# A change to a kernel

A Trainium2 kernel in raw Bass. Each change is traced through the code before it is run; then its result is given, and at the end why.

## The inputs

From the reference program:

~~~python
D_MODEL = 1024
BATCH = 1
SEQ = 256
DEPTH = 2
CHUNK = 64
Q_BLOCK = 128
ROPE_THETA = 500000.0
NORM_EPS = 1e-6
NEG_INF = -1e30
N_EVEN = (DEPTH + 1) // 2
N_ODD = DEPTH // 2
H_A = 8
Q_LORA = 256
KV_LORA = 128
NOPE_A = 64
ROPE_A = 32
V_A = 64
H_B = 8
DH_B = 64
ROT_B = DH_B // 4
H_IDX = 8
D_IDX = 32
ROT_IDX = D_IDX // 4
TOPK_MAX = 256
EVEN_SPLIT_SIZES = (Q_LORA, KV_LORA, ROPE_A, H_B * DH_B, H_B * DH_B, H_B * DH_B, H_IDX * D_IDX, D_IDX, H_IDX)
IN_EVEN = sum(EVEN_SPLIT_SIZES)
MIX_EVEN = H_A * V_A + H_B * DH_B
H_C = 8
DH_C = 64
ROT_C = DH_C // 4
IN_ODD = 3 * H_C * 2 * DH_C
MIX_ODD = H_C * 2 * DH_C
D_FF = 2816
N_EXP = 8
TOP_E = 2
D_FF_E = 3584
kernel_name = 'hybrid_mla_dsa_diffattn_moe_streaming'
_drawn_inputs = setup_inputs
def setup_inputs(seed: int = 0) -> dict:
    key = jax.random.key(seed)
    keys = jax.random.split(key, 32)
    kl = [keys[i] for i in range(32)]
    f32 = jnp.float32
    def w(i, shape, fan_in):
        return jax.random.normal(kl[i], shape, f32) * fan_in ** -0.5
    def gain(i, shape):
        return 1.0 + 0.02 * jax.random.normal(kl[i], shape, f32)
    E, O = N_EVEN, N_ODD
    return {
        'x': jax.random.normal(kl[0], (BATCH, SEQ, D_MODEL), f32),
        'ev_norm_mix': gain(1, (E, D_MODEL)),
        'ev_w_in': w(2, (E, D_MODEL, IN_EVEN), D_MODEL),
        'ev_g_q_lat': gain(3, (E, Q_LORA)),
        'ev_w_uq': w(4, (E, Q_LORA, H_A * (NOPE_A + ROPE_A)), Q_LORA),
        'ev_g_kv_lat': gain(5, (E, KV_LORA)),
        'ev_w_ukv': w(6, (E, KV_LORA, H_A * (NOPE_A + V_A)), KV_LORA),
        'ev_g_idx_k': gain(7, (E, D_IDX)),
        'ev_w_out': w(8, (E, MIX_EVEN, D_MODEL), MIX_EVEN),
        'ev_norm_ffn': gain(9, (E, D_MODEL)),
        'ev_w_gate': w(10, (E, D_MODEL, D_FF), D_MODEL),
        'ev_w_up': w(11, (E, D_MODEL, D_FF), D_MODEL),
        'ev_w_down': w(12, (E, D_FF, D_MODEL), D_FF),
        'od_norm_mix': gain(13, (O, D_MODEL)),
        'od_w_qkv': w(14, (O, D_MODEL, IN_ODD), D_MODEL),
        'od_lambda_q1': 0.1 * jax.random.normal(kl[15], (O, DH_C), f32),
        'od_lambda_k1': 0.1 * jax.random.normal(kl[16], (O, DH_C), f32),
        'od_lambda_q2': 0.1 * jax.random.normal(kl[17], (O, DH_C), f32),
        'od_lambda_k2': 0.1 * jax.random.normal(kl[18], (O, DH_C), f32),
        'od_g_sub': gain(19, (O, 2 * DH_C)),
        'od_w_out': w(20, (O, MIX_ODD, D_MODEL), MIX_ODD),
        'od_norm_ffn': gain(21, (O, D_MODEL)),
        'od_w_router': w(22, (O, D_MODEL, N_EXP), D_MODEL),
        'od_w_gate_e': w(23, (O, N_EXP, D_MODEL, D_FF_E), D_MODEL),
        'od_w_up_e': w(24, (O, N_EXP, D_MODEL, D_FF_E), D_MODEL),
        'od_w_down_e': w(25, (O, N_EXP, D_FF_E, D_MODEL), D_FF_E),
        'final_norm': gain(26, (D_MODEL,)),
    }
def setup_inputs(seed=0):
    import zlib
    import numpy as np
    out = dict(_drawn_inputs(seed))
    spreads = {}
    factors = {'ev_g_q_lat': 3.838,
     'od_norm_mix': 2.691,
     'final_norm': 22.131,
     'od_lambda_k1': 3.233,
     'od_lambda_k2': 5.143,
     'od_g_sub': 3.308,
     'od_norm_ffn': 3.071}
    for name, (base, spread) in spreads.items():
        noise = np.random.default_rng([zlib.crc32(name.encode()), seed]).standard_normal(out[name].shape)
        drawn = base * np.exp(spread * noise) if base else spread * noise
        out[name] = __import__('jax').numpy.asarray(drawn.astype(out[name].dtype))
    for name, factor in factors.items():
        out[name] = (out[name] * factor).astype(out[name].dtype)
    return out
~~~

## The kernel

This version passes the check below. Parts that the changes do not touch are left out, as marked.

~~~python
import math
from contextlib import ExitStack
import concourse.bass as bass
from concourse import mybir
ALU = mybir.AluOpType
ACT = mybir.ActivationFunctionType
AX = mybir.AxisListType
F32 = mybir.dt.float32
F32R = mybir.dt.float32r
I32 = mybir.dt.int32
U32 = mybir.dt.uint32
P = 128
S, D = 256, 1024
T = S // P
KC = D // P
EPS = 1e-6
# ... lines 17 to 19 left out
H = 8
NOPE, ROPE_A, V_A = 64, 32, 64
DH = 64
Q_LORA, KV_LORA = 256, 128
D_IDX = 32
D_FF, D_FF_E, N_EXP = 2816, 3584, 8
IN_EVEN = 2248
C_Q, C_KV, K_ROPE, Q_B, K_B, V_B, Q_I, K_I, W_I = 0, 256, 384, 416, 928, 1440, 1952, 2208, 2240
# ... lines 28 to 30 left out
IN_COLS = [(C_Q, Q_B), (Q_I, IN_EVEN), (Q_B, K_B), (K_B, V_B), (V_B, Q_I)]
LAMBDA_INIT = 0.8 - 0.6 * math.exp(-0.3)
RAW, HL = 7, 3
TW = 2048
# ... lines 35 to 37 left out
FFN_STEPS = 6
# ... lines 39 to 48 left out
LAST = N_EXP - 1
FILL_FFN, FILL_QKV, FILL_MOE = 8, 24, 40
QKV_COLS = [0, 1024, 2048, 512, 1536, 2560]
# ... lines 52 to 54 left out
G_MIX0, G_QL, G_KV, G_FFN0, G_MIX1, G_SUB, G_FFN1, N_GAINS = 0, 8, 10, 11, 19, 27, 28, 36
K_ID, K_IOTA, K_TRI, K_HID, K_E, N_CONST = 0, 128, 256, 384, 768, 776
# ... lines 57 to 75 left out
def trunk(nc, a):
    x_in, consts_in, rope_in, out = a["x"], a["consts"], a["rope"], a["out"]
    with ExitStack() as ctx:
        base = 16512
        limit = 229368
        def at(name, offset, shape, dt=F32):
            return nc.alloc_sbuf_tensor_at(name, shape, dt, offset=offset).ap()
        top = [base]
# ... lines 84 to 91 left out
        def sem(name):
            return ctx.enter_context(nc.semaphore(name))
        raw, _ = sb("raw", [P, RAW, TW])
        w_hi, _ = sb("w_hi", [P, HL, TW], F32R)
        w_lo, _ = sb("w_lo", [P, HL, TW], F32R)
        x, _ = sb("x_sb", [P, T, D])
        xt_hi, xt_at = sb("xt_hi", [P, KC, S], F32R)
        xt_lo, _ = sb("xt_lo", [P, KC, S], F32R)
        z, z_at = sb("z", [P, T, ZW])
        qa, qa_at = sb("qa", [P, T, H, NOPE + ROPE_A])
        ka, ka_at = sb("ka", [P, T, H, NOPE + ROPE_A])
        qk_t, qk_at = sb("qk_t", [P, 2, KC, S])
# ... lines 104 to 106 left out
        pt, _ = sb("pt", [P, 2, 2, P])
        cst, _ = sb("cst", [P, N_CONST])
        rope, _ = sb("rope_sb", [P, T, N_ROT])
        key_mask, _ = sb("key_mask", [P, T, S])
        gains, _ = sb("gains", [P, N_GAINS])
        stat, _ = sb("stat", [P, 96])
        sums, _ = sb("sums", [P, 64])
        peak, _ = sb("peak", [P, 4, 2])
        recip, _ = sb("recip", [P, 8])
        top8, _ = sb("top8", [P, 8])
        over, _ = sb("over", [P, 5], I32)
        rows, _ = sb("rows", [P, 4 * T], U32)
        slot_rows = nc.dram_tensor("slot_rows", [SLOTS, D], F32, kind="Internal").ap()
        ix_b1 = [at("ix_b1_0", ka_at, [P, 512]), at("ix_b1_1", ka_at + 4096, [P, 512])]
        xn = at("xn", z_at + 16384, [P, T, D])
# ... lines 122 to 128 left out
        ob_lo = at("ob_lo", qk_at + 4096, [P, 4, S], F32R)
        rope_tmp = at("rope_tmp", ka_at + 2048, [P, 2, 2 * T * H * DH // 8])
        oc_hi = at("oc_hi", qa_at, [P, 4, S], F32R)
        oc_lo = at("oc_lo", qa_at + 4096, [P, 4, S], F32R)
        last_hi = at("last_hi", z_at + 16384, [P, 2, S], F32R)
        last_lo = at("last_lo", z_at + 18432, [P, 2, S], F32R)
# ... lines 135 to 142 stand in the diff
        zeros = at("zeros", qa_at, [P, D])
        gain_row = at("gain_row", idx_at, [P, D])
        y_hi = at("y_hi", qa_at, [P, D], F32R)
        y_lo = at("y_lo", qa_at + 4096, [P, D], F32R)
        sel = at("sel", qa_at + 8192, [P, T, P], F32R)
        sel_t = at("sel_t", qa_at + 9216, [P, S], F32R)
# ... lines 149 to 153 left out
        top_i = at("top_i", pr_at + 4864, [P, T, 8], U32)
        over_s = at("over_s", sc_at + 1024, [P, 144])
        wr = at("wr", pr_at + 4096, [P, KC, N_EXP])
        wr_hi = at("wr_hi", pr_at + 4352, [P, KC, N_EXP], F32R)
        wr_lo = at("wr_lo", pr_at + 4608, [P, KC, N_EXP], F32R)
# ... lines 159 to 163 left out
        ident = cst[:, K_ID:K_ID + P]
        iota = cst[:, K_IOTA:K_IOTA + P]
        tri = cst[:, K_TRI:K_TRI + P]
        iota_e = cst[:, K_E:K_E + 8]
        ones, _ = sb("ones", [P, P])
        ones_r, _ = sb("ones_r", [P, P], F32R)
        tri_r, _ = sb("tri_r", [P, P], F32R)
        iota_1, _ = sb("iota_1", [P, P])
        chose_r, _ = sb("chose_r", [P, T, 8], F32R)
        hidden = [cst[:, K_HID:K_HID + P], cst[:, K_HID + P:K_HID + P + S]]
        B = [nc.alloc_psum_tensor(f"bank{i}", [P, 512], F32).ap() for i in range(8)]
# ... lines 175 to 185 left out
        squares = sem("squares")
        var_ready = sem("var_ready")
        root_ready = sem("root_ready")
        src_ready = sem("src_ready")
        fill_t = sem("fill_t")
        fill_hi = sem("fill_hi")
        fill_lo = sem("fill_lo")
        inv_ready = sem("inv_ready")
# ... lines 194 to 202 left out
        x_added = sem("x_added")
# ... lines 204 to 224 left out
        lam_exp = sem("lam_exp")
        f_silu = sem("f_silu")
        f_h = sem("f_h")
        f_t = sem("f_t")
# ... lines 229 to 243 stand in the diff
        y_out = sem("y_out")
        y_stored = sem("y_stored")
        y_rows_known = sem("y_rows_known")
        y_got_landed = sem("y_got_landed")
# ... lines 248 to 255 left out
        gathered = sem("gathered")
        xg_hi_ready = sem("xg_hi_ready")
        xg_lo_ready = sem("xg_lo_ready")
# ... lines 259 to 267 left out
        gain_row_landed = sem("gain_row_landed")
        rows_scaled = sem("rows_scaled")
# ... lines 270 to 282 left out
        def pre_tiles():
            t = []
            def in_tile(q, half):
                c0, c1 = IN_COLS[q]
# ... lines 287 to 366 left out
        def _(act):
            act.dma_start(cst[:, :], consts_in).then_inc(cst_landed, 16)
            act.dma_start(gain_rows[G_MIX0:G_MIX0 + 8, :], a["ev_norm_mix"][0].rearrange("(c p) -> c p", p=P)).then_inc(mix_landed, 16)
            def hi_part(i, size=None):
# ... lines 371 to 374 left out
                act.activation(w_hi[:, i % HL, 0:size], raw[:, i % RAW, 0:size], ACT.Copy).then_inc(hi_ready, 1)
            def hi_piece(i, c):
# ... lines 377 to 380 left out
                part = act.activation(w_hi[:, i % HL, n * c:n * c + n], raw[:, i % RAW, n * c:n * c + n], ACT.Copy)
                if c == 3:
                    part.then_inc(hi_ready, 1)
# ... lines 384 to 391 left out
                        hi_piece(tile, 2 * (i - first) + 1)
            def job_hi(j, i):
                g = T_MOE + i
                act.wait_ge(raw_landed[g % RAW], j * (16 * JOB // RAW) + 16 * (g // RAW + 1))
# ... lines 396 to 403 stand in the diff
                       .then_inc(squares, 1)
                    counts["squares"] += 1
            def root(c0, n):
                counts["var"] += 1
                act.wait_ge(var_ready, counts["var"])
                act.activation(stat[:, c0:c0 + n], stat[:, c0:c0 + n], ACT.Sqrt).then_inc(root_ready, 1)
            filled = [0, 0]
            def fill(gain, banks=4, per=2):
                for g in range(banks):
                    filled[1] += 1
                    act.wait_ge(fill_t, filled[1])
                    for c in range(per * g, min(per * g + per, per * banks)):
                        if gain is None:
                            scale = 1.0
                        else:
                            if gain(c) is None:
                                continue
                            scale = gains[:, gain(c):gain(c) + 1]
                        act.activation(xt_hi[:, c, :], B[4 + g][:, (c % per) * S:(c % per + 1) * S], ACT.Copy, scale=scale)\
                           .then_inc(fill_hi, 1)
                        filled[0] += 1
            def qkv_unit(k):
                c0 = QKV_COLS[k]
                act.wait_ge(tile_used, T_QKV + 2 * k + 2)
                act.activation(z[:, 0, c0:c0 + 512], B[2 * (k % 2)][:, :], ACT.Copy, scale=stat[:, 4:5]).then_inc(unit_out[11 + k], 1)
            def in_unit(q):
# ... lines 430 to 437 stand in the diff
                        act.activation(xt_hi[:, c, b * P:b * P + P], B[block_bank(b, k)][:, (c % 4) * P:(c % 4 + 1) * P], ACT.Copy,
                                       scale=gains[:, gain(c):gain(c) + 1]).then_inc(fill_hi, 1)
            def fill_o(layer, half, b):
                dst = (xt_hi, ob_hi, oc_hi, ob_hi)[2 * layer + half]
                act.wait_ge(o_t, 4 * layer + 2 * half + b + 1)
                act.activation(dst[:, 0:4, b * P:b * P + P], B[o_bank(half, b)].rearrange("p (c t) -> p c t", c=4), ACT.Copy,
                               scale=gains[:, G_SUB:G_SUB + 1] if layer else 1.0).then_inc(o_filled_hi, 1)
# ... lines 445 to 452 left out
            act.wait_ge(inv_ready, 1)
# ... lines 454 to 456 left out
            for k in range(2):
                act.wait_ge(lat_t, k + 1)
                for c in range(2 * k, min(2 * k + 2, 3)):
                    act.activation(lat_hi[:, c, :], B[4 + k][:, (c % 2) * S:(c % 2 + 1) * S], ACT.Copy,
                                   scale=gains[:, G_QL + c:G_QL + c + 1]).then_inc(lat_filled_hi, 1)
            hi_part(5)
            def latent_squares(k, c0, n):
                for b in range(T):
                    act.wait_ge(squares, counts["squares"])
                    act.activation(junk[:, 0:n], z[:, b, c0:c0 + n], ACT.Square, scale=n ** -0.5,
                                   accum_out=stat[:, 8 + 2 * k + b:9 + 2 * k + b]).then_inc(squares, 1)
# ... lines 468 to 476 left out
            act.wait_ge(inv_ready, 2)
            act.wait_ge(tile_used, T_UQ + 1)
            q0 = qa[:, 0].rearrange("p h d -> p (h d)")
            act.activation(q0[:, 0:512], B[6][:, 0:512], ACT.Copy, scale=stat[:, 8:9]).then_inc(unit_out[5], 1)
            act.activation(q0[:, 512:768], B[4][:, 0:256], ACT.Copy, scale=stat[:, 8:9]).then_inc(unit_out[6], 1)
            hi_part(7)
            act.wait_ge(tile_used, T_UKV + 1)
            for q in range(2):
# ... lines 485 to 487 left out
                act.activation(z[:, 0, V_MLA + 256 * q:V_MLA + 256 * q + 256].rearrange("p (h d) -> p h d", h=4),
                               src[:, :, NOPE:], ACT.Copy, scale=stat[:, 10:11]).then_inc(unit_out[7 + q], 1)
# ... lines 490 to 587 left out
            for n in range(FFN_STEPS + 1):
# ... lines 589 to 602 left out
                if d:
                    c = 4 if n < FFN_STEPS else 2
                    for b in range(T):
                        act.wait_ge(f_t, 2 * (n - 1) + b + 1)
                        dst, bank = (ht_hi, B[4]) if n < FFN_STEPS else (last_hi, B[4 - b])
                        act.activation(dst[:, 0:c, b * P:b * P + P], bank[:, 0:c * P].rearrange("p (c t) -> p c t", c=c),
                                       ACT.Copy).then_inc(f_thi, 1)
# ... lines 610 to 621 left out
            act.wait_ge(inv_ready, 4)
# ... lines 623 to 642 left out
            def beside_second(i):
                if i == 1:
                    qkv_unit(5)
                elif i == 3:
                    fill_o(1, 0, 0)
                elif i == 6:
                    fill_o(1, 0, 1)
                hi_halves(i, [(T_OUT1 + 1, 1), (T_OUT1 + 2, 4)])
            attend_odd(1, beside_second)
            root(HEAD_MS + 8, 4)
# ... lines 653 to 682 stand in the diff
                for k in range(2):
                    act.wait_ge(gathered, j * 2 + 2 + k + 1)
                    act.activation(xg_hi[:, 4 * k:4 * k + 4, :], B[1 + 2 * k].rearrange("p (c t) -> p c t", c=4), ACT.Copy)\
                       .then_inc(xg_hi_ready, 1)
            def job(j, last=False):
                for n in range(E_STEPS + 1):
# ... lines 689 to 710 left out
                    if last and n == 1:
                        act.wait_ge(y_stored, j * 16 + 16)
                        act.activation(stat[:, 92:93], ones[:, 0:1], ACT.Copy).then_inc(rows_all_stored, 1)
                    if last and n == 4:
                        act.wait_ge(sel_turned, 1)
                        act.activation(sel_t[:, :], B[7][:, 0:S], ACT.Copy).then_inc(sel_t_ready, 1)
            def leave(j):
                act.wait_ge(y_stored, j * 16 + 16)
                for i in range(AHEAD):
                    if i:
                        act.wait_ge(tile_used, j * JOB + T_MOE + JOB - 2 + i)
                        act.activation(y[:, 512 * (i - 1):512 * i], B[4 + i][:, :], ACT.Copy).then_inc(y_out, 1)
# ... lines 723 to 733 left out
            for k in range(2):
                act.wait_ge(tile_used, end * JOB + T_MOE + JOB - 1 + k)
                act.activation(y_hi[:, 512 * k:512 * k + 512], B[5 + k][:, :], ACT.Copy).then_inc(y_hi_ready, 1)
            for k in range(4):
                b, half = k % 2, k // 2
                act.wait_ge(added, k + 1)
                if half:
                    act.wait_ge(squares, counts["squares"] - 1)
                act.activation(junk[:, 512 * b:512 * b + 512], x[:, b, 512 * half:512 * half + 512], ACT.Square, scale=1.0 / 32,
# ... lines 743 to 749 stand in the diff
        def _(pool):
            gain_names = [("ev_g_q_lat", G_QL, 2), ("ev_g_kv_lat", G_KV, 1),
                    ("ev_norm_ffn", G_FFN0, 8), ("od_norm_mix", G_MIX1, 8), ("od_g_sub", G_SUB, 1),
                    ("od_norm_ffn", G_FFN1, 8)]
# ... lines 754 to 765 left out
            def rotate(qk, n):
# ... lines 767 to 778 left out
                pool.tensor_tensor(x2, x2, t1, ALU.add).then_inc(qk_roped, 1)
            rotate(z[:, :, Q_B:V_B].rearrange("p b (n d) -> p b n d", n=2 * H), 2 * H)
            pool.wait_ge(x_added, 1)
# ... lines 782 to 786 left out
            def rotate_unit(k):
                c0 = QKV_COLS[k]
# ... lines 789 to 792 left out
            rotate_unit(3)
            rotate_unit(4)
            pool.wait_ge(o_out, 8)
            pool.dma_start(wr[:, :, :], a["od_w_router"][0].rearrange("(c p) e -> p c e", p=P)).then_inc(late_landed, 16)
# ... lines 797 to 802 stand in the diff
            for b in range(T):
                for k in range(2):
                    pool.indirect_dma_start(slot_rows, bass.IndirectOffsetOnAxis(ap=rows[:, 2 * b + k:2 * b + k + 1], axis=0), xn[:, b], None)\
                        .then_inc(rows_sent, 16)
# ... lines 807 to 812 left out
        def _(dve):
            steps = [0]
            def link(ins):
                steps[0] += 1
                ins.then_inc(v_step, 1)
                dve.wait_ge(v_step, steps[0])
            def lo_part(i):
                size = size_of[i]
                dve.wait_ge(hi_ready, i + 1)
                dve.tensor_tensor(w_lo[:, i % HL, 0:size], raw[:, i % RAW, 0:size], w_hi[:, i % HL, 0:size].bitcast(F32),
                                  ALU.subtract).then_inc(lo_ready, 1)
            def lo_piece(i, c):
# ... lines 825 to 827 left out
                part = dve.tensor_tensor(w_lo[:, i % HL, n * c:n * c + n], raw[:, i % RAW, n * c:n * c + n],
                                         w_hi[:, i % HL, n * c:n * c + n].bitcast(F32), ALU.subtract)
                if c == 3:
                    part.then_inc(lo_ready, 1)
# ... lines 832 to 840 left out
            def job_lo(j, i):
                g = T_MOE + i
                dve.wait_ge(hi_ready, j * JOB + g + 1)
                dve.tensor_tensor(w_lo[:, g % HL, :], raw[:, g % RAW, :], w_hi[:, g % HL, :].bitcast(F32), ALU.subtract)\
                   .then_inc(lo_ready, 1)
            counts = {"squares": 0, "root": 0, "chunks": 0, "inverse": 0}
            def inverse_root(c0, n, squared, scale=1.0):
                counts["squares"] += squared
                dve.wait_ge(squares, counts["squares"])
                dve.tensor_scalar(stat[:, c0:c0 + n], stat[:, c0:c0 + n], scale, EPS, ALU.mult, ALU.add).then_inc(var_ready, 1)
                counts["root"] += 1
                dve.wait_ge(root_ready, counts["root"])
                dve.reciprocal(stat[:, c0:c0 + n], stat[:, c0:c0 + n]).then_inc(inv_ready, 1)
                counts["inverse"] += 1
                dve.wait_ge(inv_ready, counts["inverse"])
            def fill(gain, banks=4, chunks=8):
                for g in range(banks):
                    mine = [c for c in (2 * g, 2 * g + 1) if c < chunks]
                    counts["chunks"] += len(mine)
                    dve.wait_ge(fill_hi, counts["chunks"])
                    for c in mine:
                        scale = 1.0 if gain is None else gains[:, gain(c):gain(c) + 1]
                        dve.scalar_tensor_tensor(xt_lo[:, c, :], B[4 + g][:, (c % 2) * S:(c % 2 + 1) * S], scale,
                                                 xt_hi[:, c, :].bitcast(F32), ALU.mult, ALU.subtract).then_inc(fill_lo, 1)
            def qkv_unit(k):
                c0 = QKV_COLS[k]
                dve.wait_ge(tile_used, T_QKV + 2 * k + 2)
                dve.tensor_scalar(z[:, 1, c0:c0 + 512], B[2 * (k % 2) + 1][:, :], stat[:, 5:6], None, ALU.mult)\
                   .then_inc(unit_out[11 + k], 1)
            def in_unit(q):
                c0, c1 = IN_COLS[q]
                dve.wait_ge(tile_used, IN_TILES[q][1] + 1)
                dve.tensor_scalar(z[:, 1, c0:c1], B[2 * (q % 2) + 1][:, 0:c1 - c0], stat[:, 1:2], None, ALU.mult)\
# ... lines 874 to 882 stand in the diff
            def fill_o(layer, half, b):
                hi, dst = ((xt_hi, xt_lo), (ob_hi, ob_lo), (oc_hi, oc_lo), (ob_hi, ob_lo))[2 * layer + half]
                hi, dst = hi[:, 0:4, b * P:b * P + P].bitcast(F32), dst[:, 0:4, b * P:b * P + P]
                src = B[o_bank(half, b)].rearrange("p (c t) -> p c t", c=4)
                dve.wait_ge(o_filled_hi, 4 * layer + 2 * half + b + 1)
                if layer:
# ... lines 889 to 896 stand in the diff
                        dve.wait_ge(tile_used, (T_OUT0, T_OUT1)[layer] + 2 + q + 1)
                    part = x[:, b, 512 * q:512 * q + 512]
                    dve.tensor_tensor(part, B[2 * q + b][:, :], part, ALU.add).then_inc(x_added, 1)
            def rotate(v, n, f, col):
# ... lines 901 to 905 left out
                tmp = (sc[:, 2, 0:size], sc[:, 2, S:S + size]) if size <= S else (sc[:, 0, 0:size], sc[:, 1, 0:size])
# ... lines 907 to 931 left out
            for k in range(2):
                dve.wait_ge(lat_filled_hi, 2 + k)
                for c in range(2 * k, min(2 * k + 2, 3)):
                    dve.scalar_tensor_tensor(lat_lo[:, c, :], B[4 + k][:, (c % 2) * S:(c % 2 + 1) * S],
# ... lines 936 to 941 stand in the diff
            dve.wait_ge(unit_out[0], 2)
            rotate(z[:, :, K_ROPE:Q_B].rearrange("p b (n d) -> p b n d", n=1), 1, ROPE_A // 2, R_16)
            in_unit(1)
            lo_part(5)
            inverse_root(8, 6, 6)
# ... lines 947 to 976 left out
            def index_sum(k):
# ... lines 978 to 980 left out
                for s in range(2):
# ... lines 982 to 985 left out
                    dve.scalar_tensor_tensor(key_mask[:, b, 0:nk], src, z[:, b, W_I + h:W_I + h + 1],
                                             key_mask[:, b, 0:nk] if r or s else hidden[b], ALU.mult, ALU.add).then_inc(ix_sum, 1)
# ... lines 988 to 1126 left out
            def attend_odd(half, beside):
                for i in range(H + 3):
# ... lines 1129 to 1150 left out
                    if i in (6, 10):
# ... lines 1152 to 1156 left out
                        for h in range(4):
                            part = o[:, 2 * DH * h:2 * DH * h + 2 * DH]
                            one = dve.tensor_tensor_reduce(z[:, g % 2, D + 2 * DH * h:D + 2 * DH * h + 2 * DH], part, part, 1.0 / (2 * DH), 0.0,
                                                           ALU.mult, ALU.add, stat[:, HEAD_MS + 4 * g + h:HEAD_MS + 4 * g + h + 1])
                        link(one)
            def head_norm(g0, n):
# ... lines 1163 to 1165 left out
                dve.tensor_tensor(mean, mean, recip[:, 0:4 * n], ALU.add).then_inc(var_ready, 1)
                counts["root"] += 1
                dve.wait_ge(root_ready, counts["root"])
                dve.reciprocal(mean, mean).then_inc(inv_ready, 1)
                counts["inverse"] += 1
                dve.wait_ge(inv_ready, counts["inverse"])
# ... lines 1172 to 1190 left out
            def beside_second(i):
# ... lines 1192 to 1195 left out
                elif i == 7:
                    fill_o(1, 0, 1)
                lo_halves(i, [(T_OUT1 + 1, 3), (T_OUT1 + 2, 6)])
                if i == 9:
                    head_norm(2, 1)
            attend_odd(1, beside_second)
# ... lines 1202 to 1221 stand in the diff
                    dve.wait_ge(xg_hi_ready, j * 2 + 2 + k + 1)
                    e = dve.tensor_tensor(xg_lo[:, 4 * k:4 * k + 4, :], B[1 + 2 * k].rearrange("p (c t) -> p c t", c=4),
                                          xg_hi[:, 4 * k:4 * k + 4, :].bitcast(F32), ALU.subtract)
                e.then_inc(xg_lo_ready, 1)
            def small(c, n=16):
                return moe_s[:, c:c + n]
            def pair(c):
                return small(c).rearrange("p (b e) -> p b e", b=T)
            lg, top, gap, pick = pair(0), pair(16), small(32, 2), small(40, 4).rearrange("p (b k) -> p b k", b=T)
# ... lines 1231 to 1252 stand in the diff
                link(dve.scalar_tensor_tensor(spot[:, b, 0:1], B[6 + b][:, 0:1], 1.0, chose[:, b, 0:1], ALU.add, ALU.mult))
# ... lines 1254 to 1263 stand in the diff
            dve.tensor_copy(over[:, 0:1], cum[:, 7:8]).then_inc(routed, 1)
            for b in range(T):
# ... lines 1266 to 1275 stand in the diff
                one = dve.tensor_scalar(this[:, o], rank, float(o + 1), None, ALU.is_equal)
            link(one)
            link(dve.tensor_tensor(over_e, this, iota_e.unsqueeze(1).to_broadcast([P, MAX_OVER, 8]), ALU.mult))
            dve.memset(number[:, MAX_OVER:MAX_OVER + 1], 0.0)
            dve.tensor_reduce(number[:, 0:MAX_OVER], over_e, AX.X, ALU.add)
            link(dve.tensor_scalar(last_at[:, 0:MAX_OVER + 1], iota[:, 0:MAX_OVER + 1], cum[:, 7:8], float(LAST), ALU.is_equal, ALU.mult))
            dve.tensor_tensor(over[:, 1:MAX_OVER + 2], number[:, 0:MAX_OVER + 1], last_at[:, 0:MAX_OVER + 1], ALU.add).then_inc(routed, 1)
# ... lines 1283 to 1291 left out
            for b in range(T):
                one = dve.scalar_tensor_tensor(moved_of[:, b], spot[:, b], float(P), moved, ALU.is_gt, ALU.mult)
# ... lines 1294 to 1319 left out
            def select_last():
                for b in range(T):
                    one = dve.tensor_scalar(sel[:, b, :], iota_1, spot[:, b, LAST:N_EXP], None, ALU.is_equal)
                one.then_inc(sel_ready, 1)
# ... lines 1324 to 1371 left out
            def add_scattered(k):
# ... lines 1373 to 1375 left out
                dve.scalar_tensor_tensor(part, B[SCATTER_BANKS[k]][:, :], gate_7[:, b:b + 1], part, ALU.mult, ALU.add).then_inc(added, 1)
            for k in range(2):
                dve.wait_ge(y_hi_ready, k + 1)
                dve.tensor_tensor(y_lo[:, 512 * k:512 * k + 512], B[5 + k][:, :],
                                  y_hi[:, 512 * k:512 * k + 512].bitcast(F32), ALU.subtract).then_inc(y_lo_ready, 1)
# ... lines 1381 to 1387 left out
            dve.wait_ge(squares, counts["squares"])
            mean = stat[:, LAST_MS:LAST_MS + 2]
            dve.scalar_tensor_tensor(mean, mean, EPS, stat[:, LAST_MS + 2:LAST_MS + 4], ALU.add, ALU.add).then_inc(var_ready, 1)
            counts["root"] += 1
            dve.wait_ge(root_ready, counts["root"])
            dve.reciprocal(mean, mean).then_inc(inv_ready, 1)
            counts["inverse"] += 1
            dve.wait_ge(inv_ready, counts["inverse"])
# ... lines 1396 to 1399 left out
        def _(pe):
            def three(out_ap, l_hi, l_lo, r_hi, r_lo, first, last):
                pe.matmul(out_ap, l_hi, r_hi, start=first, stop=False)
                pe.matmul(out_ap, l_hi, r_lo, start=False, stop=False)
                return pe.matmul(out_ap, l_lo, r_hi, start=False, stop=last)
# ... lines 1405 to 1417 left out
            def fill(source, chunks=8):
                for g in range((chunks + 1) // 2):
                    mine = [c for c in (2 * g, 2 * g + 1) if c < chunks]
                    for c in mine:
                        for b in range(T):
                            m = pe.transpose(B[4 + g][:, (c % 2) * S + b * P:(c % 2) * S + b * P + P], source(b, c), ident)
                    m.then_inc(fill_t, 1)
                chunks_filled[0] += chunks
# ... lines 1426 to 1433 stand in the diff
                chunks_filled[0] += KC
            def in_half(q, half):
                tile, (c0, c1) = IN_TILES[q][half], IN_COLS[q]
                width = c1 - c0
# ... lines 1438 to 1454 left out
            def out_half(layer, half, b, q):
                tile = (T_OUT0, T_OUT1)[layer] + 2 * half + q
                o_hi, o_lo = ((xt_hi, xt_lo), (ob_hi, ob_lo), (oc_hi, oc_lo), (ob_hi, ob_lo))[2 * layer + half]
                pe.wait_ge(o_filled_lo, 4 * layer + 2 * half + b + 1)
                pe.wait_ge(hi_ready, tile + 1)
                for c in range(4):
                    with_hi(B[2 * q + b][:, :], o_hi[:, c, b * P:b * P + P], o_lo[:, c, b * P:b * P + P], hi_of(tile, c, 512),
                            half == 0 and c == 0)
                    if c % 2:
                        yield
                pe.wait_ge(lo_ready, tile + 1)
                for c in range(4):
                    m = with_lo(B[2 * q + b][:, :], o_hi[:, c, b * P:b * P + P], lo_of(tile, c, 512), half == 1 and c == 3)
                if b == 1:
                    m.then_inc(tile_used, 1)
                elif half == 1:
                    m.then_inc(out_done, 1)
                yield
            def all_of(pieces):
                for _ in pieces:
                    pass
# ... lines 1476 to 1633 left out
            def fill_o(layer, half, b):
                pe.wait_ge(o_normed if layer else o_out, 2 * half + b + 1)
                if layer:
                    o = z[:, b, 512 * half:512 * half + 512]
                else:
                    o = o_a[:, b, :] if half == 0 else z[:, b, Q_B:K_B]
                for c in range(4):
                    m = pe.transpose(B[o_bank(half, b)][:, c * P:c * P + P], o[:, c * P:c * P + P], ident)
                m.then_inc(o_t, 1)
# ... lines 1643 to 1836 left out
            fill_o(1, 1, 0)
            all_of(ahead_out)
            all_of(out_half(1, 1, 0, 0))
            all_of(out_half(1, 1, 0, 1))
            fill_o(1, 1, 1)
# ... lines 1842 to 1874 stand in the diff
                    for c in range(4 * half, 4 * half + 4):
                        m = pe.transpose(B[1 + 2 * half][:, (c % 4) * P:(c % 4 + 1) * P], xg_tok[:, c * P:c * P + P], ident)
                    m.then_inc(gathered, 1)
            def turn_sel():
                pe.wait_ge(sel_ready, 2)
                for b in range(T):
# ... lines 1881 to 1892 stand in the diff
                        g = T_MOE + i
                        pe.wait_ge(hi_ready, j * JOB + g + 1)
                        for c in range(4):
                            kc = 4 * k + c
                            with_hi(B[bank][:, :], xg_hi[:, kc, :], xg_lo[:, kc, :], hi_of(g, c, 512), kc == 0)
# ... lines 1898 to 1909 left out
                pe.wait_ge(xg_lo_ready, j + 1)
# ... lines 1911 to 2003 left out
~~~

## The check

Each version is built for the chip and then run in the instruction-level simulator with its race detector on. The run must end, and the outputs must be finite and agree with the reference within bounds. A version can fail by a data race, a semaphore race, a deadlock, NaN or inf, wrong values, a read of memory that it has not written, or a refusal by the build. The simulator fills memory that was never written with NaN and refuses most reads of bytes that still belong to an earlier tile.

## Change 1, to the kernel above

~~~diff
--- before.py
+++ after.py
@@ -135,8 +135,7 @@
         ht_hi = at("ht_hi", z_at + 8192, [P, 4, S], F32R)
         ht_lo = at("ht_lo", z_at + 12288, [P, 4, S], F32R)
         o_a = at("o_a", qa_at, [P, T, 512])
-        xn_hi = at("xn_hi", qk_at + 8192, [P, T, D], F32R)
-        xn_lo = at("xn_lo", qk_at, [P, T, D], F32R)
+        lg_t = at("lg_t", qa_at + 4096, [P, S])
         xg_hi = at("xg_hi", xt_at, [P, KC, P], F32R)
         xg_lo = at("xg_lo", xt_at + 4096, [P, KC, P], F32R)
         xg_tok = at("xg_tok", xt_at + 8192, [P, D])
@@ -229,15 +228,15 @@
         f_thi = sem("f_thi")
         f_tlo = sem("f_tlo")
         f_add = sem("f_add")
-        xn_split = sem("xn_split")
-        xn_split_lo = sem("xn_split_lo")
+        logits_copied = sem("logits_copied")
+        logits_turned = sem("logits_turned")
         wr_split = sem("wr_split")
         wr_split_lo = sem("wr_split_lo")
         logits = sem("logits")
         chosen = sem("chosen")
+        gap_ready = sem("gap_ready")
         iota_ready = sem("iota_ready")
         counted = sem("counted")
-        hi_gathered = sem("hi_gathered")
         rows_gained = sem("rows_gained")
         gate_exp = sem("gate_exp")
         places = sem("places")
@@ -396,8 +395,8 @@
                 act.wait_ge(tile_used, j * JOB + g - HL + 1)
                 act.activation(w_hi[:, g % HL, :], raw[:, g % RAW, :], ACT.Copy).then_inc(hi_ready, 1)
             counts = {"squares": 0, "var": 0}
-            def token_squares(col):
-                for b in range(T):
+            def token_squares(col, blocks=range(T)):
+                for b in blocks:
                     if b:
                         act.wait_ge(squares, counts["squares"])
                     act.activation(junk, x[:, b], ACT.Square, scale=1.0 / 32, accum_out=stat[:, col + b:col + b + 1])\
@@ -430,8 +429,8 @@
                 c0, c1 = IN_COLS[q]
                 act.wait_ge(tile_used, IN_TILES[q][1] + 1)
                 act.activation(z[:, 0, c0:c1], B[2 * (q % 2)][:, 0:c1 - c0], ACT.Copy, scale=stat[:, 0:1]).then_inc(unit_out[q], 1)
-            def fill_block(b, gain):
-                for k in range(2):
+            def fill_block(b, gain, halves=(0, 1)):
+                for k in halves:
                     filled[1] += 1
                     act.wait_ge(fill_t, filled[1])
                     for c in range(4 * k, 4 * k + 4):
@@ -653,30 +652,32 @@
             fill_o(1, 1, 0)
             root(HEAD_MS + 12, 4)
             hi_part(T_OUT1 + 3)
-            fill_o(1, 1, 1)
+            job_hi(0, 0)
             act.activation(ident_r, ident, ACT.Copy).then_inc(wr_split, 1)
             act.wait_ge(late_landed, 32)
             act.activation(wr_hi[:, :, :], wr[:, :, :], ACT.Copy).then_inc(wr_split, 1)
-            job_hi(0, 0)
+            fill_o(1, 1, 1)
+            def scale_rows(b):
+                act.wait_ge(rows_gained, 1 + 2 * b)
+                act.wait_ge(inv_ready, 8 + b)
+                act.activation(xn[:, b], xn[:, b], ACT.Copy, scale=stat[:, 6 + b:7 + b]).then_inc(rows_scaled, 1)
+            act.wait_ge(x_added, 6)
+            token_squares(6, [0])
+            root(6, 1)
             fill_block(0, lambda c: G_FFN1 + c)
+            fill_block(1, lambda c: G_FFN1 + c, [0])
+            scale_rows(0)
+            fill_block(1, lambda c: G_FFN1 + c, [1])
+            token_squares(6, [1])
+            root(7, 1)
+            scale_rows(1)
             job_hi(0, 1)
-            fill_block(1, lambda c: G_FFN1 + c)
-            act.wait_ge(x_added, 8)
-            token_squares(6)
-            root(6, 2)
-            act.wait_ge(inv_ready, 8)
-            for b in range(T):
-                act.wait_ge(rows_gained, b + 1)
-                act.activation(xn_hi[:, b], xn[:, b], ACT.Copy, scale=stat[:, 6 + b:7 + b]).then_inc(xn_split, 1)
-            job_hi(0, 2)
             for k in range(2):
-                act.wait_ge(hi_gathered, k + 1)
+                act.wait_ge(gathered, k + 1)
                 act.activation(xg_hi[:, 4 * k:4 * k + 4, :], B[1 + 2 * k].rearrange("p (c t) -> p c t", c=4), ACT.Copy)\
                    .then_inc(xg_hi_ready, 1)
-            for b in range(T):
-                act.wait_ge(xn_split_lo, b + 1)
-                act.activation(xn[:, b], xn[:, b], ACT.Copy, scale=stat[:, 6 + b:7 + b]).then_inc(rows_scaled, 1)
-            act.wait_ge(chosen, 2)
+            job_hi(0, 2)
+            act.wait_ge(gap_ready, 1)
             act.activation(moe_s[:, 32:34], moe_s[:, 32:34], ACT.Exp).then_inc(gate_exp, 1)
             def take_next(j):
                 act.wait_ge(tile_used, j * JOB + T_MOE + job_tiles(E_STEPS - 1)[1][-1] + 1)
@@ -743,7 +744,7 @@
                                accum_out=stat[:, LAST_MS + k:LAST_MS + k + 1]).then_inc(squares, 1)
                 counts["squares"] += 1
             root(LAST_MS, 2)
-            act.wait_ge(inv_ready, 9)
+            act.wait_ge(inv_ready, 10)
             act.wait_ge(half_gained, 1)
             act.activation(x[:, 0, 0:512], gained, ACT.Copy, scale=stat[:, LAST_MS:LAST_MS + 1]).then_inc(done, 1)
         @block.gpsimd
@@ -797,6 +798,10 @@
             pool.dma_start(final_gain[:, :], a["final_norm"].rearrange("(o d) -> o d", o=1).to_broadcast([P, D]))\
                 .then_inc(late_landed, 16)
             pool.dma_start(gain_row, a["od_norm_ffn"].to_broadcast([P, D])).then_inc(gain_row_landed, 16)
+            pool.wait_ge(gain_row_landed, 16)
+            for b, c0, n, added_so_far in ((0, 0, D, 6), (1, 0, 512, 7), (1, 512, 512, 8)):
+                pool.wait_ge(x_added, added_so_far)
+                pool.tensor_tensor(xn[:, b, c0:c0 + n], x[:, b, c0:c0 + n], gain_row[:, c0:c0 + n], ALU.mult).then_inc(rows_gained, 1)
             pool.wait_ge(rows_scaled, T)
             pool.wait_ge(rows_known, 1)
             pool.wait_ge(rows_cleared, 16 * (COLS + 1))
@@ -874,9 +879,9 @@
                    .then_inc(unit_out[q], 1)
             def fill_block(b, gain):
                 for k in range(2):
-                    counts["chunks"] += 4
-                    dve.wait_ge(fill_hi, counts["chunks"])
                     for c in range(4 * k, 4 * k + 4):
+                        counts["chunks"] += 1
+                        dve.wait_ge(fill_hi, counts["chunks"])
                         dve.scalar_tensor_tensor(xt_lo[:, c, b * P:b * P + P], B[block_bank(b, k)][:, (c % 4) * P:(c % 4 + 1) * P],
                                                  gains[:, gain(c):gain(c) + 1], xt_hi[:, c, b * P:b * P + P].bitcast(F32),
                                                  ALU.mult, ALU.subtract).then_inc(fill_lo, 1)
@@ -889,8 +894,8 @@
                     dve.scalar_tensor_tensor(dst, src, gains[:, G_SUB:G_SUB + 1], hi, ALU.mult, ALU.subtract).then_inc(o_filled_lo, 1)
                 else:
                     dve.tensor_tensor(dst, src, hi, ALU.subtract).then_inc(o_filled_lo, 1)
-            def add_out(layer, b):
-                for q in range(2):
+            def add_out(layer, b, quarters=(0, 1)):
+                for q in quarters:
                     if b == 0:
                         dve.wait_ge(out_done, 2 * layer + q + 1)
                     else:
@@ -936,6 +941,7 @@
                                              gains[:, G_QL + c:G_QL + c + 1], lat_hi[:, c, :].bitcast(F32),
                                              ALU.mult, ALU.subtract).then_inc(lat_filled_lo, 1)
             dve.wait_ge(small_landed, 16 * 12)
+            dve.tensor_scalar(iota_1, iota, 1.0, None, ALU.add).then_inc(iota_ready, 1)
             for k in range(2):
                 dve.tensor_tensor_reduce(lam_in[:, 2 * k], lam_in[:, 2 * k], lam_in[:, 2 * k + 1], 1.0, 0.0, ALU.mult,
                                          ALU.add, stat[:, LAM + k:LAM + k + 1]).then_inc(lam_dots, 1)
@@ -1202,20 +1208,15 @@
             fill_o(1, 1, 0)
             head_norm(3, 1)
             lo_part(T_OUT1 + 3)
+            job_lo(0, 0)
             fill_o(1, 1, 1)
-            dve.tensor_scalar(iota_1, iota, 1.0, None, ALU.add).then_inc(iota_ready, 1)
             dve.wait_ge(wr_split, 4)
             dve.tensor_tensor(wr_lo[:, :, :], wr[:, :, :], wr_hi[:, :, :].bitcast(F32), ALU.subtract).then_inc(wr_split_lo, 1)
             add_out(1, 0)
-            job_lo(0, 0)
-            dve.wait_ge(gain_row_landed, 16)
-            def gain_rows_of(b):
-                dve.wait_ge(x_added, 6 + 2 * b)
-                dve.tensor_tensor(xn[:, b], x[:, b], gain_row, ALU.mult).then_inc(rows_gained, 1)
-            gain_rows_of(0)
+            inverse_root(6, 1, 1)
+            add_out(1, 1, [0])
             fill_block(0, lambda c: G_FFN1 + c)
-            add_out(1, 1)
-            gain_rows_of(1)
+            add_out(1, 1, [1])
             fill_block(1, lambda c: G_FFN1 + c)
             def take_next(j):
                 for k in range(2):
@@ -1231,22 +1232,34 @@
             tmp, spot, pick_0 = pair(80), pair(96), pair(184)
             ov, cum, rank, number, last_at = (small(c, 8) for c in (120, 128, 136, 168, 176))
             this, over_e = (over_s[:, c:c + 24].rearrange("p (o e) -> p o e", o=MAX_OVER) for c in (0, 24))
-            def two_best(b):
-                dve.wait_ge(logits, b + 1)
-                link(dve.tensor_copy(lg[:, b], B[b][:, 0:8]))
-                link(dve.max(top[:, b], lg[:, b]))
-                link(dve.max_index(top_i[:, b], top[:, b], lg[:, b]))
-                link(dve.tensor_copy(pick[:, b], top_i[:, b, 0:2]))
+            dve.wait_ge(logits, 1)
+            dve.tensor_copy(lg_t[0:N_EXP, :], B[0][0:N_EXP, 0:S]).then_inc(logits_copied, 1)
+            counts["squares"] += 1
+            dve.wait_ge(squares, counts["squares"])
+            dve.tensor_scalar(stat[:, 7:8], stat[:, 7:8], 1.0, EPS, ALU.mult, ALU.add).then_inc(var_ready, 1)
+            dve.wait_ge(logits_turned, 1)
+            link(dve.tensor_copy(small(0), B[1][:, 0:T * N_EXP]))
+            for b in range(T):
+                one = dve.max(top[:, b], lg[:, b])
+            link(one)
+            for b in range(T):
+                one = dve.max_index(top_i[:, b], top[:, b], lg[:, b])
+            link(one)
+            link(dve.tensor_copy(pick, top_i[:, :, 0:2]))
+            for b in range(T):
                 dve.tensor_scalar(pick_0[:, b], iota_e, pick[:, b, 0:1], None, ALU.is_equal)
-                link(dve.tensor_scalar(tmp[:, b], iota_e, pick[:, b, 1:2], None, ALU.is_equal))
-                dve.tensor_tensor(chose_r[:, b], pick_0[:, b], tmp[:, b], ALU.add).then_inc(chosen, 1)
-            two_best(0)
-            inverse_root(6, 2, 2)
-            job_lo(0, 1)
-            two_best(1)
+                one = dve.tensor_scalar(tmp[:, b], iota_e, pick[:, b, 1:2], None, ALU.is_equal)
+            link(one)
+            dve.tensor_tensor(chose_r[:, :, :], pick_0, tmp, ALU.add).then_inc(chosen, 1)
+            counts["root"] += 1
+            dve.wait_ge(root_ready, counts["root"])
+            dve.reciprocal(stat[:, 7:8], stat[:, 7:8]).then_inc(inv_ready, 1)
+            counts["inverse"] += 1
+            dve.wait_ge(inv_ready, counts["inverse"])
             link(dve.tensor_tensor(gap, top[:, :, 1], top[:, :, 0], ALU.subtract))
-            link(dve.tensor_tensor(gap, gap, stat[:, 6:8], ALU.mult))
+            dve.tensor_tensor(gap, gap, stat[:, 6:8], ALU.mult).then_inc(gap_ready, 1)
             chose = chose_r[:, :, :].bitcast(F32)
+            dve.wait_ge(chosen, 1)
             dve.wait_ge(iota_ready, 1)
             dve.wait_ge(places, 1)
             for b in range(T):
@@ -1254,10 +1267,6 @@
             for b in range(T):
                 one = dve.tensor_scalar(sel[:, b, :], iota_1, spot[:, b, 0:1], None, ALU.is_equal)
             one.then_inc(sel_ready, 1)
-            for b in range(T):
-                dve.wait_ge(xn_split, b + 1)
-                dve.scalar_tensor_tensor(xn_lo[:, b], xn[:, b], stat[:, 6 + b:7 + b], xn_hi[:, b].bitcast(F32),
-                                         ALU.mult, ALU.subtract).then_inc(xn_split_lo, 1)
             dve.wait_ge(counted, 1)
             link(dve.tensor_scalar(ov, B[5][:, 0:8], float(P), None, ALU.is_gt))
             link(dve.tensor_tensor_scan(cum, ones[:, 0:8], ov, 0.0, ALU.mult, ALU.add))
@@ -1266,10 +1275,8 @@
                 link(dve.scalar_tensor_tensor(spot[:, b], B[6 + b][:, 0:8], 1.0, chose[:, b], ALU.add, ALU.mult))
             dve.wait_ge(routed, 1)
             n_over = dve.value_load(over[0:1, 0:1], min_val=0, max_val=MAX_OVER)
-            for k in range(2):
-                dve.wait_ge(gathered, k + 1)
-                one = dve.tensor_copy(xg_lo[:, 4 * k:4 * k + 4, :], B[2 * k].rearrange("p (c t) -> p c t", c=4))
-            one.then_inc(xg_lo_ready, 1)
+            job_lo(0, 1)
+            take_next(-1)
             job_lo(0, 2)
             link(dve.tensor_tensor(rank, cum, ov, ALU.mult))
             for o in range(MAX_OVER):
@@ -1426,8 +1433,8 @@
             def chunk_filled(kc, first):
                 if first:
                     pe.wait_ge(fill_lo, chunks_filled[0] - KC + kc + 1)
-            def fill_block(b):
-                for k in range(2):
+            def fill_block(b, halves=(0, 1)):
+                for k in halves:
                     for c in range(4 * k, 4 * k + 4):
                         m = pe.transpose(B[block_bank(b, k)][:, (c % 4) * P:(c % 4 + 1) * P], x[:, b, c * P:c * P + P], ident)
                     m.then_inc(fill_t, 1)
@@ -1842,33 +1849,41 @@
             all_of(out_half(1, 1, 1, 0))
             pe.wait_ge(x_added, 6)
             fill_block(0)
-            all_of(out_half(1, 1, 1, 1))
-            def router(b):
-                if b == 0:
-                    pe.wait_ge(wr_split_lo, 1)
-                for c in range(KC):
+            last_half = out_half(1, 1, 1, 1)
+            next(last_half)
+            pe.wait_ge(x_added, 7)
+            fill_block(1, [0])
+            all_of(last_half)
+            def router(b, chunks):
+                for c in chunks:
                     pe.wait_ge(fill_lo, FILL_MOE + KC * b + c + 1)
                     x_hi, x_lo = xt_hi[:, c, b * P:b * P + P], xt_lo[:, c, b * P:b * P + P]
-                    m = three(B[b][:, 0:N_EXP], x_hi, x_lo, wr_hi[:, c, :], wr_lo[:, c, :], c == 0, c == KC - 1)
-                m.then_inc(logits, 1)
-            router(0)
+                    m = three(B[0][0:N_EXP, b * P:b * P + P], wr_hi[:, c, :], wr_lo[:, c, :], x_hi, x_lo, c == 0, c == KC - 1)
+                if b == 1 and c == KC - 1:
+                    m.then_inc(logits, 1)
+            def keep_busy(n):
+                for _ in range(n):
+                    pe.matmul(B[2][:, :], xt_hi[:, 0, 0:P], xt_hi[:, 0:2, :], start=True, stop=True)
+            pe.wait_ge(wr_split_lo, 1)
+            router(0, range(0, 4))
             pe.wait_ge(x_added, 8)
-            fill_block(1)
-            router(1)
+            fill_block(1, [1])
+            router(0, range(4, KC))
+            router(1, range(KC))
+            keep_busy(2)
+            pe.wait_ge(logits_copied, 1)
+            for b in range(T):
+                m = pe.transpose(B[1][:, b * N_EXP:(b + 1) * N_EXP], lg_t[0:N_EXP, b * P:b * P + P], ident[0:N_EXP, 0:N_EXP])
+            m.then_inc(logits_turned, 1)
+            keep_busy(8)
             pe.wait_ge(wr_split, 4)
             pe.wait_ge(chosen, 1)
             pe.matmul(B[6][:, 0:8], tri_r, chose_r[:, 0], start=True, stop=True)
             pe.matmul(B[7][:, 0:8], ones_r, chose_r[:, 0], start=True, stop=False)
+            pe.matmul(B[7][:, 0:8], tri_r, chose_r[:, 1], start=False, stop=True).then_inc(places, 1)
             pe.matmul(B[5][:, 0:8], ones_r, chose_r[:, 0], start=True, stop=False)
-            pe.wait_ge(chosen, 2)
-            pe.matmul(B[7][:, 0:8], tri_r, chose_r[:, 1], start=False, stop=True).then_inc(places, 1)
             pe.matmul(B[5][:, 0:8], ones_r, chose_r[:, 1], start=False, stop=True).then_inc(counted, 1)
-            def gather_first(part, half):
-                for c in range(4 * half, 4 * half + 4):
-                    dst = B[(1 if part is xn_hi else 0) + 2 * half][:, (c % 4) * P:(c % 4 + 1) * P]
-                    for b in range(T):
-                        m = pe.matmul(dst, part[:, b, c * P:c * P + P], sel[:, b, :], start=(b == 0), stop=(b == 1))
-                m.then_inc(hi_gathered if part is xn_hi else gathered, 1)
+            keep_busy(3)
             def turn_next(j):
                 pe.wait_ge(x_rows_landed, j * 16 + 16)
                 for half in range(2):
@@ -1881,12 +1896,13 @@
                     m = pe.matmul(B[7][:, b * P:b * P + P], sel[:, b, :], ident_r[:, :], start=True, stop=True)
                 m.then_inc(sel_turned, 1)
             pe.wait_ge(sel_ready, 1)
-            pe.wait_ge(xn_split, 2)
+            pe.wait_ge(rows_scaled, T)
             for half in range(2):
-                gather_first(xn_hi, half)
-            pe.wait_ge(xn_split_lo, 2)
-            for half in range(2):
-                gather_first(xn_lo, half)
+                for c in range(4 * half, 4 * half + 4):
+                    for b in range(T):
+                        m = pe.matmul(B[1 + 2 * half][:, (c % 4) * P:(c % 4 + 1) * P], xn[:, b, c * P:c * P + P],
+                                      sel[:, b, :].bitcast(F32), start=(b == 0), stop=(b == 1))
+                m.then_inc(gathered, 1)
             def job(j, last=False):
                 def products(tiles, bank):
                     for k, i in enumerate(tiles):
~~~

### Trace

1. Hunks in order.
- `xn_hi`/`xn_lo` go; `lg_t` [P, 256] F32 is placed at `qa_at + 4096`.
- Semaphores: `xn_split`, `xn_split_lo`, `hi_gathered` go; `logits_copied`, `logits_turned`, `gap_ready` come.
- ACT: `token_squares` takes blocks and `fill_block` takes halves. The tail is reordered around `job_hi(0, 0..2)`, `scale_rows`, `root(6,1)`, `root(7,1)`; the last `inv_ready` wait becomes 10.
- Pool: three multiplies write `xn` and count `rows_gained`.
- DVE: `fill_block` waits per chunk; `add_out` takes quarters; `iota_1` is built early; routing is batched; `take_next(-1)` makes `xg_lo`.
- PE: split `fill_block`, interrupted `last_half`, transposed router in B[0], turn in B[1], `keep_busy` in B[2], fp32 gather into B[1] and B[3].

2. Does `job_hi(0,0)` ahead of ACT's `fill_o(1,1,1)` close a cycle? It waits `tile_used` for the tile three back. If the experts follow the four out tiles directly, that tile is `T_OUT1 + 1`, of half 0. PE runs `all_of(ahead_out)` and half 1's block 0 before `fill_o(1,1,1)`. The contents of `ahead_out` are left out, but half 0 does not need the fourth `fill_o`. DVE's `job_lo(0,0)` needs only that `hi_ready`. `late_landed` 32 comes from two Pool DMAs behind `o_out` 8. No printed cycle.

3. `x_added`. Layer 0 gives 4. `add_out(1,0)` gives 5 and 6, `add_out(1,1,[0])` 7, `add_out(1,1,[1])` 8. The 7 needs `tile_used` from `out_half(1,1,1,0)`, issued before PE's `fill_block(0)`. PE then does `next(last_half)`, waits 7, turns chunks 0..3 of block 1, and finishes `last_half`, which gives the count for 8. DVE reaches the 7 after `inverse_root(6,1,1)`, which needs ACT's `token_squares(6,[0])` and `root(6,1)`; ACT needs only `x_added` 6. No loop.

4. Transpose counts. PE increments `fill_t` in order (0,0), (0,1), (1,0), (1,1); ACT takes the same order. ACT's `scale_rows(0)` between the halves of block 1 needs `rows_gained` 1 (Pool after 6) and `inv_ready` 8, already produced. DVE emits `fill_lo` 41..48 for block 0 and 49..56 for block 1, matching `FILL_MOE + KC * b + c + 1` with `FILL_MOE` 40. PE's first router half needs 44, reached before DVE waits for tile use in `add_out(1,1,[1])`.

5. Which banks does early `fill_block(1,[0])` hit? `block_bank` is left out. It now runs without waiting for block 0's fills and while B[3] holds a partial sum. Distinct banks outside 0..3 make it safe. The printed lines neither show nor contradict that, so this stays a residual risk.

6. DVE's `fill_block` now waits for `fill_hi` per chunk. Before, all four chunks of a bank were counted first. Now DVE may read chunk 0 while ACT reads chunk 1 of the same bank. The data is safe: both are reads of finished transposes, and `xt_hi` chunk c is complete at its own count. The Trainium skill's PSUM page says ScalarE and VectorE reads of one bank × quadrant at once raise `PSUM_COLLISION` on the chip. So the access is hazardous on hardware; whether the simulator's detector counts two reads as a conflict is not shown. It is the one real exposure found.

7. Does ACT read `x[:, 1]` in `token_squares(6,[1])` with only `x_added` 6 waited? ACT's preceding `fill_block(1,[1])` waits for a `fill_t` that PE issues after `pe.wait_ge(x_added, 8)`. Closed through PE. The `squares` wait orders the `junk` rewrite.

8. Pool multiplies. All operands are SBUF F32, so legal for GpSimd. `gain_row_landed` 16 is waited for, and `x_added` 6, 7, 8 guard the slices. `rows_gained` ends at 3; `scale_rows(1)` waits 1 + 2 = 3. `xn` overlies part of `z`, including DVE square scratch perhaps; those uses precede the head norms that the out products depend on. The wait on 6 orders them.

9. Norm counts. `root(6,1)` yields `inv_ready` 8. For block 1, DVE adds EPS to column 7 after `squares`, ACT roots it, and DVE's reciprocal gives 9 after choosing. ACT parks in `scale_rows(1)` for 9. Does DVE need anything later from ACT first? It needs `logits`, `logits_turned` and `root_ready`; ACT's fills and root are already issued. Closed. The last norm gives 10, as the new wait says.

10. Router. Stationary `wr_hi[:, c, :]` is [128, 8] and moving x is [128, 128], so the output is 8 × 128 in B[0]. Block 0's group interleaves only with transposes into `block_bank(1,1)`; block 1's first `start` clears bits after group 0 has finished, and the data stays. B[0] was last read for `x_added` 5. DVE copies [8, 256] into `lg_t`; its bytes overlap `oc_lo`, whose reads by PE precede these products, and `y_lo`, written much later.

11. Turn. A [8, 128] input with the 8 × 8 identity gives [128, 8], twice, into columns 0..15 of B[1]. B[1] was last read for `x_added` 7. `small(0)` takes exactly those 16 columns, matching `pair(0)`. The `link` after each batch guards the maxima, indices, pick and masks; `chosen` 1 is waited for by both PE and DVE before `chose_r` is read.

12. `keep_busy` writes 512 columns of B[2], last read for `x_added` 6, and nobody reads the result. Its operand `xt_hi[:, 0:2, :]` was filled before `fill_lo` let the router run. `xg_hi` overlays those bytes, but ACT writes it after `gathered`, and the Trainium skill's TensorE page says matmuls complete in program order. Closed.

13. Routing matmuls. B[7] gets the ones product and then the tri product of block 1, with `places` on the last; B[6] completes earlier. B[5] has its own group and `counted`. `iota_1` is written early in its own buffer after fills that already depended on the constants; `iota_ready` 1 still guards its use.

14. Gather. PE waits for `sel_ready` 1 and `rows_scaled` 2. Both operands are fp32 (`sel` bitcast, `xn` F32); the output is 128 × 128, four closed groups per bank. B[1] was read by DVE before `sel_ready`, and B[3] before `x_added` 8. `gathered` reaches 1 and 2; ACT copies, DVE's `take_next(-1)` waits `xg_hi_ready` 1 and 2 on full banks and gives `xg_lo_ready` 1, which job 0 needs. Later jobs start from `gathered` 3. The scaled rows are the same values that the indirect DMAs send.

15. DVE's `job_lo(0,1)` now sits before `take_next(-1)`. ACT issues `job_hi(0,1)` before waiting for `gathered`, and the gather needs nothing from `job_lo`. `job_hi(0,2)` comes after `xg_hi`, and DVE's `job_lo(0,2)` after `xg_lo`. `gap_ready` follows the gap product and guards the Exp.

16. Weighing: counts, values and waits agree throughout. The riskiest new access is the overlapped ACT and DVE read of one bank in step 6; its data dependence closes at `dve.wait_ge(fill_hi, counts["chunks"])`, but a bank-conflict rule that covers reads would catch it. Next is the unseen `block_bank` map of step 5. The forecast is a pass, with a data race or bank conflict the main alternative.

Verdict before the run: it passes the check (chance of passing: 66 in 100).

### Result

The version failed with a data race.

~~~text
PsumBankConflict: PSUM bank conflict (core 0): DVE READ(bank6) and the earlier Activation READ(bank6) both use PSUM bank 6, partitions 0-31, and nothing orders them: the earlier instruction is Activation instruction #154 and engine DVE is only synchronized with Activation instructions through #151.
Prior Instruction I-1550 : ACT Activation out=[dt.float32r@xt_hi_53_set+768:[[2048, 128], [1, 128]]] in=[dt.float32@bank6_set+384:[[512, 128], [1, 128]], 0, dt.float32@gains_66_set+14:[[36, 128], [1, 1]], 0] func=ActivationFunctionType.Copy  update:S[fill_hi]++1
Current Instruction I-3157 : DVE TensorScalarPtr wait:S[fill_hi]>=9 out=[dt.float32r@xt_lo_54_set:[[2048, 128], [1, 128]]] in=[dt.float32@bank6_set:[[512, 128], [1, 128]], dt.float32@gains_66_set+11:[[36, 128], [1, 1]], dt.float32@xt_hi_53_set:[[2048, 128], [1, 128]]] op0=AluOpType.mult reverse0=False op1=AluOpType.subtract reverse1=False apply_transpose=False is_tensor_scalar_addr=False is_scalar_tensor_tensor=True is_tensor_tensor_scan=False negate_second_output=False  update:S[fill_lo]++1
~~~

## Trying a fix

Step 6 found this fault. At `fill_hi` 9, DVE reads chunk 0 (`gains` +11) from bank 6, while Activation #154 reads chunk 3 (+14); DVE is synchronized only through #151. Waiting for all four chunks, here 12, restores bank ownership for every caller.

~~~diff
--- before.py
+++ after.py
@@ -880,7 +880,7 @@
             def fill_block(b, gain):
                 for k in range(2):
+                    counts["chunks"] += 4
+                    dve.wait_ge(fill_hi, counts["chunks"])
                     for c in range(4 * k, 4 * k + 4):
-                        counts["chunks"] += 1
-                        dve.wait_ge(fill_hi, counts["chunks"])
                         dve.scalar_tensor_tensor(xt_lo[:, c, b * P:b * P + P], B[block_bank(b, k)][:, (c % 4) * P:(c % 4 + 1) * P],
                                                  gains[:, gain(c):gain(c) + 1], xt_hi[:, c, b * P:b * P + P].bitcast(F32),
~~~

Each DVE read of a block bank now follows all four ACT reads of it, in both layers. Totals of `fill_hi` and `fill_lo` are unchanged, and ACT needs nothing from DVE inside a group of four, so no wait cycle appears. A second fault may have been hidden, since the failure came in the first layer: the unseen `block_bank` map and the placement of `junk` under the new order remain the risks. A pass is more likely. Chance of passing: 77 in 100.

The patched version passed the check.

The pass confirms that one wait per bank is enough and that no second fault stood behind this one in the check; the patched version was not run on a chip. The patch cures the fault. It gives up the overlap of ACT's and DVE's reads within one block bank, and keeps the rest of the change. The single hunk covers both layers' calls of DVE's `fill_block`, and the printed lines show no other place to mend.

## Why change 1 failed

The deciding rule is in the Trainium skill's PSUM page: two engines on one bank and quadrant at once conflict, reads against reads included, even at disjoint columns. Before the change, `counts["chunks"] += 4` and a single wait ahead of the chunk loop held DVE back until ACT's last read of the bank. A chip would be exposed too: the page measured ScalarE and VectorE reads of one bank as raising `PSUM_COLLISION` and mostly returning wrong data. This kernel on a chip: not run.

The trace in hindsight. Step 6 reached the fault: "DVE may read chunk 0 while ACT reads chunk 1 of the same bank". It then left open whether two reads count. Step 6 fell back on each chunk being complete at its own count, and step 16 on `dve.wait_ge(fill_hi, counts["chunks"])`, although that wait covers the data of one chunk and not the bank. So step 16's claim that "counts, values and waits agree throughout" is false for this wait. The page cited in step 6 includes reads against reads, and a data race fails the check. That made a failure the better forecast.

Step 6 also did not ask where the helper runs first. `FILL_FFN` = 8 and `G_FFN0` = 11 point to the layer 0 call at count 9, well before the MoE fills that step 4 counted.

The `block_bank` map of step 5 is the same in the patched version, which passed, so that risk did not materialise in the check. Of the deciding steps, 3, 4, 9 and 14 hold.

To carry over. When a wait on another engine's progress is made finer than one PSUM bank, check whether that engine still has later accesses, reads included, to the same bank and quadrant, in every call of the shared helper. Two reads by ScalarE and VectorE of one bank and quadrant need an order even when the data is ready.
